# A change to a kernel

A Trainium2 kernel in Tile. Each change is traced through the code before it is run; then its result is given, and at the end why.

## The reference

~~~python
import jax, jax.numpy as jnp
from jax import lax
import numpy as np
D_MODEL = 1024
BATCH = 1
SEQ = 512
DEPTH = 2
N_META = 16
D_CONV = D_MODEL
CONV_WIDTH = 31
D_RWKV = D_MODEL
HEAD_SIZE = 64
N_RWKV_HEADS = D_RWKV // HEAD_SIZE
RANK_W = 64
RANK_A = 64
RANK_G = 128
D_FF = 2816
LN_EPS = 1e-5
GN_EPS = 64e-5
ALPHA = (2 * DEPTH) ** 0.25
BETA = (8 * DEPTH) ** -0.25
RWKV_COLS = 3 * D_RWKV + RANK_W + RANK_A + RANK_G
N_IN = 2 * D_CONV + RWKV_COLS + 2 * D_MODEL
kernel_name = "hybrid_conformer_rwkv7_macaron_deepnorm"
def _layer_norm(x, g, b, eps=LN_EPS):
    xf = x.astype(jnp.float32)
    mu = jnp.mean(xf, axis=-1, keepdims=True)
    var = jnp.mean(jnp.square(xf - mu), axis=-1, keepdims=True)
    y = (xf - mu) * lax.rsqrt(var + eps)
    return (y * g.astype(jnp.float32) + b.astype(jnp.float32)).astype(x.dtype)
def _swiglu(x, wg, wu, wd):
    return (jax.nn.silu(x @ wg) * (x @ wu)) @ wd
def _shift(z):
    return jnp.pad(z, ((0, 0), (1, 0), (0, 0)))[:, :-1]
def _conv_branch(glu_a, glu_b, conv_w, conv_b, ln_g, ln_b, wo):
    u = glu_a * jax.nn.sigmoid(glu_b)
    kern = conv_w[:, None, :].astype(u.dtype)
    u = lax.conv_general_dilated(u, kern, window_strides=(1,),
                                 padding=[(CONV_WIDTH - 1, 0)],
                                 dimension_numbers=("NWC", "WIO", "NWC"),
                                 feature_group_count=D_CONV) + conv_b
    u = jax.nn.silu(_layer_norm(u, ln_g, ln_b))
    return u @ wo
def _rwkv7_scan(r, decay, k, v, kk, a):
    B, L, H, N = r.shape
    xs = tuple(jnp.moveaxis(t, 1, 0) for t in (r, decay, k, v, kk, a))
    def step(S, inp):
        r_t, w_t, k_t, v_t, kk_t, a_t = inp
        sa = jnp.einsum("bhvk,bhk->bhv", S, -kk_t)
        S = (S * w_t[:, :, None, :]
             + sa[..., None] * (kk_t * a_t)[:, :, None, :]
             + v_t[..., None] * k_t[:, :, None, :])
        y = jnp.einsum("bhvk,bhk->bhv", S, r_t)
        return S, y
    S0 = jnp.zeros((B, H, N, N), jnp.float32)
    _, ys = lax.scan(step, S0, xs)
    return jnp.moveaxis(ys, 0, 1)
def _rwkv_branch(zr, time_mix, w0, w_up, a0, a_up, g_up, k_k, k_a, r_k, lnx_g, lnx_b, wo):
    B, L, _ = zr.shape
    H, N = N_RWKV_HEADS, HEAD_SIZE
    zr = zr + (_shift(zr) - zr) * time_mix
    r, k, v, zw, za, zg = jnp.split(
        zr, np.cumsum([D_RWKV, D_RWKV, D_RWKV, RANK_W, RANK_A]).tolist(), axis=-1)
    w = -jax.nn.softplus(-(w0 + jnp.tanh(zw) @ w_up)) - 0.5
    decay = jnp.exp(-jnp.exp(w.astype(jnp.float32)))
    a = jax.nn.sigmoid(a0 + za @ a_up)
    g = jax.nn.sigmoid(zg) @ g_up
    kk = (k * k_k).reshape(B, L, H, N).astype(jnp.float32)
    kk = kk / jnp.maximum(jnp.linalg.norm(kk, axis=-1, keepdims=True), 1e-12)
    k = k * (1.0 + (a - 1.0) * k_a)
    hd = lambda t: t.reshape(B, L, H, N).astype(jnp.float32)
    rh, kh, vh, ah = hd(r), hd(k), hd(v), hd(a)
    y = _rwkv7_scan(rh, decay.reshape(B, L, H, N), kh, vh, kk, ah)
    mu = jnp.mean(y, axis=-1, keepdims=True)
    var = jnp.mean(jnp.square(y - mu), axis=-1, keepdims=True)
    y = ((y - mu) * lax.rsqrt(var + GN_EPS)).reshape(B, L, D_RWKV)
    y = y * lnx_g.astype(jnp.float32) + lnx_b.astype(jnp.float32)
    bonus = jnp.sum(rh * kh * r_k.astype(jnp.float32), axis=-1, keepdims=True) * vh
    y = (y + bonus.reshape(B, L, D_RWKV)).astype(zr.dtype) * g
    return y @ wo
def _mixer(x, w_in, time_mix, conv_w, conv_b, conv_ln_g, conv_ln_b, conv_wo,
           w0, w_up, a0, a_up, g_up, k_k, k_a, r_k, lnx_g, lnx_b, rwkv_wo, w_out):
    z = x @ w_in
    glu_a, glu_b, zr, gate_c, gate_r = jnp.split(
        z, np.cumsum([D_CONV, D_CONV, RWKV_COLS, D_MODEL]).tolist(), axis=-1)
    yc = _conv_branch(glu_a, glu_b, conv_w, conv_b, conv_ln_g, conv_ln_b, conv_wo)
    yr = _rwkv_branch(zr, time_mix, w0, w_up, a0, a_up, g_up, k_k, k_a, r_k,
                      lnx_g, lnx_b, rwkv_wo)
    h = jax.nn.sigmoid(gate_c) * yc + jax.nn.sigmoid(gate_r) * yr
    return h @ w_out
def setup_inputs(seed: int = 0) -> dict:
    key = jax.random.key(seed)
    ks = iter(jax.random.split(key, 40))
    nrm = lambda shape, s: jax.random.normal(next(ks), shape, jnp.float32) * s
    gain = lambda shape: 1.0 + nrm(shape, 0.02)
    D, F, Ld = D_MODEL, D_FF, DEPTH
    return {
        "x": nrm((BATCH, SEQ, D), 1.0),
        "meta_tokens": nrm((N_META, D), 1.0),
        "ln1_g": gain((Ld, D)), "ln1_b": nrm((Ld, D), 0.02),
        "ffn1_wg": nrm((Ld, D, F), D ** -0.5),
        "ffn1_wu": nrm((Ld, D, F), D ** -0.5),
        "ffn1_wd": nrm((Ld, F, D), F ** -0.5 * BETA),
        "w_in": nrm((Ld, D, N_IN), D ** -0.5),
        "time_mix": jax.random.uniform(next(ks), (Ld, RWKV_COLS), jnp.float32),
        "conv_w": nrm((Ld, CONV_WIDTH, D_CONV), CONV_WIDTH ** -0.5),
        "conv_b": nrm((Ld, D_CONV), 0.02),
        "conv_ln_g": gain((Ld, D_CONV)), "conv_ln_b": nrm((Ld, D_CONV), 0.02),
        "conv_wo": nrm((Ld, D_CONV, D), D_CONV ** -0.5),
        "w0": jax.random.uniform(next(ks), (Ld, D_RWKV), jnp.float32, -6.0, 1.0),
        "w_up": nrm((Ld, RANK_W, D_RWKV), 0.5 * RANK_W ** -0.5),
        "a0": nrm((Ld, D_RWKV), 0.1),
        "a_up": nrm((Ld, RANK_A, D_RWKV), RANK_A ** -0.5),
        "g_up": nrm((Ld, RANK_G, D_RWKV), RANK_G ** -0.5),
        "k_k": 0.85 + nrm((Ld, D_RWKV), 0.02),
        "k_a": gain((Ld, D_RWKV)),
        "r_k": nrm((Ld, N_RWKV_HEADS, HEAD_SIZE), 0.1),
        "lnx_g": gain((Ld, D_RWKV)), "lnx_b": nrm((Ld, D_RWKV), 0.02),
        "rwkv_wo": nrm((Ld, D_RWKV, D), D_RWKV ** -0.5),
        "w_out": nrm((Ld, D, D), D ** -0.5 * BETA),
        "ln2_g": gain((Ld, D)), "ln2_b": nrm((Ld, D), 0.02),
        "ffn2_wg": nrm((Ld, D, F), D ** -0.5),
        "ffn2_wu": nrm((Ld, D, F), D ** -0.5),
        "ffn2_wd": nrm((Ld, F, D), F ** -0.5 * BETA),
        "ln3_g": gain((Ld, D)), "ln3_b": nrm((Ld, D), 0.02),
    }
def reference(x, meta_tokens, ln1_g, ln1_b, ffn1_wg, ffn1_wu, ffn1_wd, w_in, time_mix,
              conv_w, conv_b, conv_ln_g, conv_ln_b, conv_wo, w0, w_up, a0, a_up, g_up,
              k_k, k_a, r_k, lnx_g, lnx_b, rwkv_wo, w_out, ln2_g, ln2_b,
              ffn2_wg, ffn2_wu, ffn2_wd, ln3_g, ln3_b):
    B = x.shape[0]
    meta = jnp.broadcast_to(meta_tokens.astype(x.dtype)[None], (B, N_META, D_MODEL))
    h = jnp.concatenate([meta, x], axis=1)
    for l in range(DEPTH):
        h = _layer_norm(ALPHA * h + 0.5 * _swiglu(h, ffn1_wg[l], ffn1_wu[l], ffn1_wd[l]),
                        ln1_g[l], ln1_b[l])
        m = _mixer(h, w_in[l], time_mix[l], conv_w[l], conv_b[l], conv_ln_g[l],
                   conv_ln_b[l], conv_wo[l], w0[l], w_up[l], a0[l], a_up[l], g_up[l],
                   k_k[l], k_a[l], r_k[l], lnx_g[l], lnx_b[l], rwkv_wo[l], w_out[l])
        h = _layer_norm(ALPHA * h + m, ln2_g[l], ln2_b[l])
        h = _layer_norm(ALPHA * h + 0.5 * _swiglu(h, ffn2_wg[l], ffn2_wu[l], ffn2_wd[l]),
                        ln3_g[l], ln3_b[l])
    return h[:, N_META:]
_drawn_inputs = setup_inputs
def setup_inputs(seed=0):
    import zlib
    import numpy as np
    out = dict(_drawn_inputs(seed))
    spreads = {}
    factors = {'conv_b': 8.0,
     'conv_ln_g': 8.0,
     'conv_ln_b': 8.0,
     'w_up': 8.0,
     'a0': 8.0,
     'k_k': 8.0,
     'k_a': 8.0,
     'lnx_g': 8.0,
     'lnx_b': 8.0}
    for name, (base, spread) in spreads.items():
        noise = np.random.default_rng([zlib.crc32(name.encode()), seed]).standard_normal(out[name].shape)
        drawn = base * np.exp(spread * noise) if base else spread * noise
        out[name] = __import__('jax').numpy.asarray(drawn.astype(out[name].dtype))
    for name, factor in factors.items():
        out[name] = (out[name] * factor).astype(out[name].dtype)
    return out
~~~

## The kernel

This version passes the check below. Parts that the changes do not touch are left out, as marked.

~~~python
from contextlib import ExitStack
import concourse.bass as bass
import concourse.tile as tile
from concourse import mybir
from concourse.masks import make_identity
F32 = mybir.dt.float32
F32R = mybir.dt.float32r
AF = mybir.ActivationFunctionType
ALU = mybir.AluOpType
AX = mybir.AxisListType
PSUM = bass.MemoryType.PSUM
DRAM = bass.MemoryType.DRAM
P = 128
D = 1024
KT = D // P
SEQ = 512
NM = 16
T = NM + SEQ
DEPTH = 2
F = 2816
FT = F // P
FH = FT // 2
TAPS = 31
HS = 64
C = 64
NCH = SEQ // C
LN_EPS = 1e-5
GN_EPS = 64e-5
ALPHA = (2 * DEPTH) ** 0.25
DECAY = 0.6065306597126334
# ... lines 31 to 37 stand in the diff
VECS = ["ln1_g", "ln1_b", "conv_b", "conv_ln_g", "conv_ln_b", "w0", "a0", "k_k", "k_a",
        "r_k", "lnx_g", "lnx_b", "ln2_g", "ln2_b", "ln3_g", "ln3_b"]
class Trunk:
    def __init__(self, ctx, tc, ins, out):
        self.ctx, self.tc, self.nc, self.d, self.out = ctx, tc, tc.nc, ins, out
    def nosync(self, later, earlier):
# ... lines 44 to 47 left out
    def split(self, x, hi, lo):
        self.nc.scalar.copy(hi, x)
        self.nc.vector.tensor_tensor(lo, x, hi.bitcast(F32), op=ALU.subtract)
    def wunit(self, *srcs, dst=None):
        srcs = [s if isinstance(s, tuple) else (slice(0, P), s) for s in srcs]
        kt = srcs[0][1].shape[1]
        raw = self.wp.tile([P, KT, P], F32, name="w_raw", bufs=WB[0])
        if dst is None:
            pool, bufs = self.wring[self.wi % len(self.wring)]
            self.wi += 1
            dst = [pool.tile([P, KT, P], F32R, name=x, bufs=bufs) for x in ("w_hi", "w_lo")]
        hi, lo = dst
        for r, src in srcs:
            self.nc.sync.dma_start(out=raw[r, :kt], in_=src)
        self.split(raw[:, :kt], hi[:, :kt], lo[:, :kt])
        return hi, lo
# ... lines 64 to 83 stand in the diff
        for k in range(nk):
            for j, (a, b) in enumerate(((hi, xh), (hi, xl), (lo, xh))):
                self.nc.tensor.matmul(pm, a[:, k, :], b[:, xk + k, s],
                                      start=first and k == 0 and j == 0,
                                      stop=last and k == nk - 1 and j == 2)
    def halves(self, x, t0, n):
        return x[:, t0:t0 + 2 * n].rearrange("p (h n) -> p h n", h=2)
    def mac(self, pm, w, x, t0, n, nk, wk=0, xk=0, first=True, last=True):
        hi, lo = w
        xh, xl = x
        nc = self.nc
        for k in range(nk):
            for j, (a, b) in enumerate(((hi, xh), (hi, xl), (lo, xh))):
                for h in range(2):
                    s = t0 + h * n
                    nc.tensor.matmul(
                        pm[:, h, :n], a[:, wk + k, :], b[:, xk + k, s:s + n],
                        start=first and k == 0 and j == 0,
                        stop=last and k == nk - 1 and j == 2)
    def setup(self):
        nc, tc, ctx = self.nc, self.tc, self.ctx
        cp = self.cp = ctx.enter_context(tc.tile_pool(name="const", bufs=1))
        self.lp = ctx.enter_context(tc.tile_pool(name="layer", bufs=2))
        self.wp = ctx.enter_context(tc.tile_pool(name="weights", bufs=3))
# ... lines 108 to 146 left out
        self.xh = cp.tile([P, KT, T], F32R, name="xh")
        self.xl = cp.tile([P, KT, T], F32R, name="xl")
# ... lines 149 to 151 left out
    def load_x(self):
        nc, tc = self.nc, self.tc
        with tc.tile_pool(name="xin", bufs=1) as xp, \
                tc.tile_pool(name="xin_ps", bufs=3, space=PSUM) as pp:
# ... lines 156 to 162 left out
            for o in range(KT):
                ps = pp.tile([P, 2, 512], F32, name="ps")
                cs = slice(o * P, (o + 1) * P)
                nc.tensor.transpose(ps[:, 0, 0:NM], meta[:, cs], self.ident[:NM, :NM])
                for i in range(4):
                    t0 = NM + (i % 2) * P if i < 2 else (i % 2) * P
# ... lines 169 to 174 left out
    def layer_vectors(self, l):
        nc, tc, lp = self.nc, self.tc, self.lp
        with tc.tile_pool(name=f"vec{l}", bufs=1) as vp, \
                tc.tile_pool(name=f"vec_ps{l}", bufs=2, space=PSUM) as pp:
# ... lines 179 to 189 left out
            vec = lp.tile([P, P], F32, name="vec")
            ps = pp.tile([P, 512], F32, name="ps")
            nc.tensor.transpose(ps[:, 0:P], nat, self.ident)
            nc.tensor.transpose(ps[:, P:P + 26], tmn, self.ident[:26, :26])
            nc.scalar.copy(vec, ps[:, :P])
            tm = lp.tile([P, 26], F32, name="tm")
            nc.scalar.copy(tm, ps[:, P:P + 26])
            omtm = lp.tile([P, 26], F32, name="omtm")
            nc.vector.tensor_scalar(omtm, tm, -1.0, 1.0, op0=ALU.mult, op1=ALU.add)
            ps = pp.tile([P, 512], F32, name="ps")
            for o in range(KT):
                nc.tensor.transpose(ps[:, o * TAPS:(o + 1) * TAPS], cwn[:, o * P:(o + 1) * P],
                                    self.ident[:TAPS, :TAPS])
            cw = lp.tile([P, KT, TAPS], F32, name="cw")
            nc.scalar.copy(cw.rearrange("p o t -> p (o t)"), ps[:, :KT * TAPS])
            v8 = lambda x: vec[:, VECS.index(x) * KT:(VECS.index(x) + 1) * KT]
            nkk = lp.tile([P, KT], F32, name="nkk")
            nc.vector.tensor_scalar_mul(nkk, v8("k_k"), -1.0)
            omka = lp.tile([P, KT], F32, name="omka")
            nc.vector.tensor_scalar(omka, v8("k_a"), -1.0, 1.0,
                                    op0=ALU.mult, op1=ALU.add)
# ... lines 211 to 220 stand in the diff
        mean = st()
        nc.tensor.matmul(mean[:, :n], self.ones, ssum[:, s], start=True, stop=True)
        sqs = []
        for g in range(2):
            ks = slice(4 * g, 4 * g + 4)
            mb = mean[:, None, :n].to_broadcast([P, 4, n])
            nc.vector.tensor_tensor(yh[:, ks], yh[:, ks], mb, op=ALU.subtract)
            sq = pool.tile([P, 4, 264], F32, name="ln_sq", bufs=2)
            nc.scalar.activation(sq[:, :, :n], yh[:, ks], AF.Square)
            sqs.append(sq)
        for sq in sqs:
            nc.vector.tensor_tensor(sq[:, 0:2, :n], sq[:, 0:2, :n], sq[:, 2:4, :n], op=ALU.add)
        sq = sqs[0]
        nc.vector.tensor_tensor(sq[:, 0:2, :n], sq[:, 0:2, :n], sqs[1][:, 0:2, :n], op=ALU.add)
        nc.vector.tensor_tensor(sq[:, 0, :n], sq[:, 0, :n], sq[:, 1, :n], op=ALU.add)
        var = st()
        nc.tensor.matmul(var[:, :n], self.ones, sq[:, 0, :n], start=True, stop=True)
        rstd = pool.tile([P, 264], F32, name="ln_rstd", bufs=2)
# ... lines 239 to 246 stand in the diff
                continue
            hi, lo = dst[0][:, o, s], dst[1][:, o, s]
            if silu:
                nc.scalar.activation(z, z, AF.Silu, bias=b)
                self.split(z, hi, lo)
            else:
                nc.scalar.activation(hi, z, AF.Identity, bias=b)
                nc.vector.scalar_tensor_tensor(lo, z, b, hi.bitcast(F32),
                                               op0=ALU.add, op1=ALU.subtract)
    def add_sum(self, ssum, y, o, s):
        if o == 1:
            self.nc.vector.tensor_tensor(ssum[:, s], y[:, 0, s], y[:, 1, s], op=ALU.add)
        elif o > 1:
            self.nc.vector.tensor_tensor(ssum[:, s], ssum[:, s], y[:, o, s], op=ALU.add)
    def residual(self, y, o, s):
        for part in self.x:
# ... lines 263 to 324 stand in the diff
            a = t0 + i * P
            ot = pool.tile([P, D], F32, name="ot", bufs=2)
            for g in range(2):
                ps = mm()
                for o in range(4):
                    nc.tensor.transpose(ps[:, o * P:(o + 1) * P], y[:, 4 * g + o, a:a + P],
# ... lines 331 to 337 stand in the diff
        self.w_in = self.d["w_in"][l].rearrange("(k p) c -> p k c", p=P)
        dram = lambda name, shape: self.dp.tile(shape, F32, name=f"{name}{l}")
        self.ys = dram("yscr", [D, T])
        self.cs = dram("cscr", [D, T])
        self.bs = dram("bscr", [D, T])
        self.gs = dram("gscr", [2 * D, T])
        self.us = dram("uscr", [D, T])
        self.ds, self.as_, self.ggs = dram("dscr", [D, T]), dram("ascr", [D, T]), dram("ggscr", [D, T])
# ... lines 346 to 398 stand in the diff
    def tv(self, x):
        return self.halves(x, 0, T // 2)
    def pv(self, pm):
        return pm[:, :, :T // 2]
    def token_mix(self, pm, i, out):
        nc = self.nc
        e = self.e1[self.e1i]
        self.e1i ^= 1
        nc.scalar.activation(self.halves(e, 1, T // 2), self.pv(pm), AF.Copy,
                             scale=self.tm[:, i:i + 1])
        nc.vector.scalar_tensor_tensor(self.tv(out), self.pv(pm), self.omtm[:, i:i + 1],
# ... lines 410 to 416 stand in the diff
        def lowrank(w, x, o, r):
            pm = self.mm()
            for j, (a, b) in enumerate(((0, 0), (0, 1), (1, 0))):
                for h in range(2):
                    nc.tensor.matmul(pm[:, h, :T // 2], w[a][r, o, :],
                                     x[b][r, h * (T // 2):(h + 1) * (T // 2)],
# ... lines 423 to 429 stand in the diff
        for o in range(KT):
            for (_, r), bias, dst in zip(up, ("w0", "a0"), (self.ds, self.as_)):
                pm = lowrank(w, x, o, r)
                t = self.tmp()
# ... lines 434 to 440 stand in the diff
        w = self.wunit(d["g_up"][self.l].rearrange("r (o c) -> r o c", c=P))
        for o in range(KT):
            pm = lowrank(w, x, o, slice(0, P))
            t = self.tmp()
            nc.vector.tensor_copy(self.tv(t), self.pv(pm))
            nc.sync.dma_start(out=self.ggs[o * P:(o + 1) * P, :], in_=t)
        self.sb = mp.tile([P, NCH, 4, 2 * C], F32, name="sb")
        self.ut = mp.tile([P, NCH * 4, C], F32, name="ut")
# ... lines 449 to 459 left out
    def glu_b(self, ct):
        pb = self.proj(8 + ct)
        self.glu_s = self.tmp("glus", 1)
        self.nc.scalar.activation(self.tv(self.glu_s), self.pv(pb), AF.Sigmoid)
    def glu_a(self, ct):
        nc = self.nc
        pa = self.proj(ct)
        nc.vector.tensor_tensor(self.tv(self.glu_s), self.pv(pa), self.tv(self.glu_s), op=ALU.mult)
        nc.sync.dma_start(out=self.us[ct * P:(ct + 1) * P, :], in_=self.glu_s)
        with self.tc.high_priority(offset=-CONV_LATE):
            self.conv(ct)
    def conv(self, ct):
        nc, cvp = self.nc, self.cvp
# ... lines 473 to 485 left out
    def gate(self, o):
        pg = self.proj(50 + o if o < KT else 42 + o - KT)
        s = self.tmp("glus", 1)
        self.nc.scalar.activation(self.tv(s), self.pv(pg), AF.Sigmoid)
        a = self.t0
        self.nc.sync.dma_start(out=self.gs[o * P:(o + 1) * P, a:], in_=s[:, a:])
    def prep(self, q):
        Q = {"G": [], "FB": [], "v": [],
             "pc": self.mp.tile([P, 4, NCH + 1], F32, name="pc", bufs=2)}
        for p in range(2):
            self.prep_pair(q, p, Q)
        return Q
    def prep_pair(self, q, p, Q):
        nc, mp = self.nc, self.mp
        pc = Q["pc"]
        i = 2 * q + p
        cs = slice(i * P, (i + 1) * P)
        chunks = lambda x: x[:, NM:].rearrange("p (c t) -> p c t", t=C)
        G = mp.tile([P, 2, 2, T], F32, name="G", bufs=4)
        FB = mp.tile([P, 2 * T], F32, name="FB", bufs=2)
# ... lines 506 to 519 left out
        tr = pn[:, 1, NM:NM + 10]
# ... lines 521 to 583 left out
    def sm(self, name):
        return self.pp.tile([P, 512], F32, name=name, bufs=1)
    def scores(self, q, Q):
        nc, mp = self.nc, self.mp
        G, FB, SB = Q["G"], Q["FB"], self.sb
        tr = self.sm("tr")
# ... lines 590 to 596 left out
        ps = [self.sc(), self.sc()]
# ... lines 598 to 637 left out
    def inverse(self, q, Q):
        nc, mp = self.nc, self.mp
        N = NCH * 4
# ... lines 641 to 676 left out
        for g in range(2):
# ... lines 678 to 682 left out
            for u in range(2):
# ... lines 684 to 694 left out
                for b0 in range(1, 4):
                    w = C - NM * b0
                    ps = self.sc()
# ... lines 698 to 704 left out
    def scan(self, q, Q):
        nc, mp = self.nc, self.mp
        G, SB, pc = Q["G"], self.sb, Q["pc"]
        hc = lambda x: x.rearrange("p (h v) -> p h v", h=4)
        def new_state():
            return mp.tile([P, 4, HS], F32, name="sv", bufs=2)
        tr = self.sm("tr")
# ... lines 712 to 744 left out
        for c in range(NCH):
            cs = slice(NM + c * C, NM + (c + 1) * C)
            hs = lambda h, w=C: slice(h * w, (h + 1) * w)
            gh = mp.tile([P, 512], F32, name="gh", bufs=2)
            tr = self.sm("tr")
# ... lines 750 to 752 left out
            tr = self.sm("tr")
# ... lines 754 to 756 left out
            ps = self.sc()
# ... lines 758 to 761 left out
            ps = self.sc()
# ... lines 763 to 792 left out
    def group_norm(self, y, np_, m):
        nc, mp = self.nc, self.mp
        g = 4 * m
        yv = y.rearrange("p m h v -> p (m h) v")
        st = mp.tile([P, 16], F32, name="gn_st", bufs=2)
# ... lines 798 to 802 left out
        nc.vector.tensor_tensor(yv, yv, sb, op=ALU.subtract)
# ... lines 804 to 808 left out
        nc.vector.tensor_tensor(yv, yv, sb, op=ALU.mult)
    def post(self, q, Q):
        nc, mp = self.nc, self.mp
        ysb, y0 = Q["y"]
        self.group_norm(ysb, P, NCH // 2)
        if y0 is not None:
            self.group_norm(y0, NM, 1)
        a = self.t0
        for p in range(2):
            i = 2 * q + p
            cs = slice(i * P, (i + 1) * P)
            for g, (b, e) in enumerate(((a, NM + 2 * P), (NM + 2 * P, T))):
                bon, gg, yf = (mp.tile([P, NM + 2 * P], F32, name=x, bufs=1)[:, 0:e - b]
                               for x in ("bon", "gg", "yf"))
                nc.sync.dma_start(out=gg, in_=self.ggs[cs, b:e])
                nc.sync.dma_start(out=bon, in_=self.bs[cs, b:e])
                pt = self.sm("tr")
                if g == 0 and y0 is not None:
                    nc.tensor.transpose(pt[:, 0:NM], y0[:, 0, 2 * p:2 * p + 2, :],
                                        self.ident[:NM, :NM])
                for j in range(2):
                    o = NM + (2 * g + j) * P - b
                    nc.tensor.transpose(pt[:, o:o + P], ysb[:, 2 * g + j, 2 * p:2 * p + 2, :],
                                        self.ident)
                nc.scalar.activation(yf, pt[:, 0:e - b], AF.Identity,
                                     bias=self.v1("lnx_b", i), scale=self.v1("lnx_g", i))
# ... lines 835 to 937 stand in the diff
        "ln2_g", "ln2_b", "ffn2_wg", "ffn2_wu", "ffn2_wd", "ln3_g", "ln3_b"]
def kernel(**inputs):
    import numpy as _np
    import concourse.bacc as _bacc
    from concourse.bass_utils import run_bass_kernel_spmd as _run
# ... lines 943 to 950 left out
    with tile.TileContext(nc) as tc, ExitStack() as ctx:
        Trunk(ctx, tc, aps, out).run()
    r = _run(nc, [arrays], core_ids=[0])
    return r.results[0]["out_0_dram"]
~~~

## The check

Each version is built for the chip and then run in the instruction-level simulator with its race detector on. The run must end, and the outputs must be finite and agree with the reference within bounds. A version can fail by a data race, a semaphore race, a deadlock, NaN or inf, wrong values, a read of memory that it has not written, or a refusal by the build. The simulator fills memory that was never written with NaN and refuses most reads of bytes that still belong to an earlier tile. Tile gives a tile its slot at its first write; tiles of one tag take their slots in the order in which the code first writes them, while other ready work may be reordered; a deadlock over slots is found when the kernel is built. The race detector takes semaphore waits and drains, with what follows from them, as order. Queue order serves between TensorE's matmuls and transposes, except in the row-tile case below; on another engine it does not order a compute instruction's write after an earlier compute instruction's read, whatever the distance. It also counts as data races, when nothing orders them, two engines on one PSUM bank and 32-partition quadrant, reads included; two matmuls from different row tiles of one tiling mode into one bank and quadrant; and two Pool instructions in which different Q7 cores both read or both write the same 16 partitions, the cores being counted from each operand's start partition. A wait on an engine's compute instruction covers its earlier compute instructions. Most reads of SBUF or PSUM bytes last written under another tensor's name are refused, padding included.

## Change 1, to the kernel above

~~~diff
--- before.py
+++ after.py
@@ -31,7 +31,7 @@
 REUSE = "tile"
 WB = (2, 2)
 XW, XF = 2, 2
-HEAD, TAIL, JTAIL = 2, 2, 4
+TAIL, JTAIL = 2, 4
 B4 = 4
 FILL = (2, 2, (6, 6, 9, 2), (1, 1, 1, 2))
 CONV_LATE = 4000
@@ -64,20 +64,24 @@
     def ring(self, *more):
         self.wring = [x for x in ((self.wp, WB[1]),) + more for _ in range(x[1])]
         self.wi = 0
-    def stream(self, jobs, head=0, tail=0, between=None):
+    def stream(self, jobs, tail=0, between=None):
         def run(js):
-            ws = [load() for load, half in js]
+            ws = [load() for load, mac, evac in js]
             for h in range(2):
                 if h == 1 and js is end and between is not None:
                     between()
-                for w, (load, half) in zip(ws, js):
-                    half(w, h)
+                for w, (load, mac, evac) in zip(ws, js):
+                    evac(h, mac(w, h))
         end = jobs[len(jobs) - tail:]
-        if head:
-            run(jobs[:head])
-        for job in jobs[head:len(jobs) - tail]:
+        for job in jobs[:len(jobs) - tail]:
             run([job])
         run(end)
+    def enter(self, name, **kw):
+        pool = self.tc.tile_pool(name=name, bufs=1, reuse_waits=REUSE, **kw)
+        return pool, pool.__enter__()
+    @staticmethod
+    def leave(pool):
+        pool.__exit__(None, None, None)
     def mac1(self, pm, w, x, s, nk, xk=0, first=True, last=True):
         hi, lo = w
         xh, xl = x
@@ -211,10 +215,10 @@
         self.layers.append((vec, tm, omtm, cw, nkk, omka))
     def use_layer(self, l):
         self.vec, self.tm, self.omtm, self.cw, self.nkk, self.omka = self.layers[l]
-    def v1(self, name, o):
+    def v1(self, name, o, vec=None):
         i = VECS.index(name) * KT + o
-        return self.vec[:, i:i + 1]
-    def layer_norm(self, h, y, ssum, t0, n, gname, bname, pool, st, dst, silu=False):
+        return (self.vec if vec is None else vec)[:, i:i + 1]
+    def layer_norm(self, h, y, ssum, t0, n, gname, bname, pool, st, dst, vec, silu=False):
         nc = self.nc
         s = slice(t0 + h * n, t0 + (h + 1) * n)
         yh = y[:, :, s]
@@ -239,8 +243,8 @@
         nc.scalar.activation(rstd[:, :n], var[:, :n], AF.Sqrt, bias=self.eps[:, 0:1])
         nc.vector.reciprocal(rstd[:, :n], rstd[:, :n])
         for o in range(KT):
-            z, b = yh[:, o], self.v1(bname, o)
-            nc.vector.scalar_tensor_tensor(z, z, self.v1(gname, o), rstd[:, :n],
+            z, b = yh[:, o], self.v1(bname, o, vec)
+            nc.vector.scalar_tensor_tensor(z, z, self.v1(gname, o, vec), rstd[:, :n],
                                            op0=ALU.mult, op1=ALU.mult)
             if dst is None:
                 nc.scalar.activation(z, z, AF.Identity, bias=b)
@@ -263,62 +267,85 @@
             self.nc.vector.scalar_tensor_tensor(
                 y[:, o, s], part[:, o, s].bitcast(F32), ALPHA, y[:, o, s],
                 op0=ALU.mult, op1=ALU.add)
-    def ffn(self, l, which, t0, n, gname, bname, final=False):
+    def ffn(self, l, which, t0, n, gname, bname, pre, final=False):
         nc, tc = self.nc, self.tc
         wg = self.d[f"ffn{which}_wg"][l].rearrange("(k p) c -> p k c", p=P)
         wu = self.d[f"ffn{which}_wu"][l].rearrange("(k p) c -> p k c", p=P)
         wd = self.d[f"ffn{which}_wd"][l].rearrange("(k p) c -> p k c", p=P)
-        with tc.tile_pool(name=f"ffn{l}{which}", bufs=1, reuse_waits=REUSE) as fp, \
-                tc.tile_pool(name=f"ffn_ps{l}{which}", bufs=1, space=PSUM, reuse_waits=REUSE) as pp:
-            self.ring(*self.wx, (fp, XF))
-            y = fp.tile([P, KT, T], F32, name="y")
-            ssum = fp.tile([P, T], F32, name="ssum")
-            hh, hl = (fp.tile([P, FH, T], F32R, name=x) for x in ("hh", "hl"))
-            tok = [slice(t0 + h * n, t0 + (h + 1) * n) for h in range(2)]
-            def mm(name="mm", bufs=6):
-                return pp.tile([P, 512], F32, name=name, bufs=bufs)
-            def st():
-                return mm("st", 2)
-            def up(fc, f):
-                cs = slice(fc * P, (fc + 1) * P)
-                def half(w, h):
-                    s = tok[h]
-                    pg, pu = mm(), mm()
-                    self.mac1(pg[:, :n], w[0], self.x, s, KT)
-                    self.mac1(pu[:, :n], w[1], self.x, s, KT)
-                    g = fp.tile([P, 264], F32, name="g", bufs=3)[:, :n]
-                    nc.scalar.activation(g, pg[:, :n], AF.Silu)
-                    nc.vector.tensor_tensor(g, g, pu[:, :n], op=ALU.mult)
-                    self.split(g, hh[:, f, s], hl[:, f, s])
-                return lambda: (self.wunit(wg[:, :, cs]), self.wunit(wu[:, :, cs])), half
-            def down(fh, o):
-                cs = slice(o * P, (o + 1) * P)
-                cuts = (0, 6), (6, FH)
-                def half(w, h):
-                    s = tok[h]
-                    pd = mm()
-                    for wi, (a, b) in zip(w, cuts):
-                        self.mac1(pd[:, :n], wi, (hh, hl), s, b - a, a, a == 0, b == FH)
-                    yv = y[:, o, s]
-                    if fh == 0:
-                        nc.scalar.mul(yv, pd[:, :n], 0.5)
-                        self.residual(y, o, s)
-                    else:
-                        nc.vector.scalar_tensor_tensor(yv, pd[:, :n], 0.5, yv,
-                                                       op0=ALU.mult, op1=ALU.add)
-                        self.add_sum(ssum, y, o, s)
-                return lambda: [self.wunit(wd[:, fh * FH + a:fh * FH + b, cs])
-                                for a, b in cuts], half
-            jobs = []
-            for fh in range(2):
-                jobs += [up(fh * FH + f, f) for f in range(FH)]
-                jobs += [down(fh, o) for o in range(KT)]
-            def norm(h):
-                self.layer_norm(h, y, ssum, t0, n, gname, bname, fp, st, None if final else self.x)
-            self.stream(jobs, HEAD, TAIL, lambda: norm(0))
-            norm(1)
-            if final:
-                self.store(y, t0, n, fp, mm)
+        ppool, pp = self.enter(f"ffn_ps{l}{which}", space=PSUM)
+        tok = [slice(t0 + h * n, t0 + (h + 1) * n) for h in range(2)]
+        def mm(name="mm", bufs=6):
+            return pp.tile([P, 512], F32, name=name, bufs=bufs)
+        def st():
+            return mm("st", 2)
+        def up(fc, f):
+            cs = slice(fc * P, (fc + 1) * P)
+            def load():
+                return self.wunit(wg[:, :, cs]), self.wunit(wu[:, :, cs])
+            def mac(w, h):
+                ps = mm(), mm()
+                for i in range(2):
+                    self.mac1(ps[i][:, :n], w[i], self.x, tok[h], KT)
+                return ps
+            def evac(h, ps):
+                g = fp.tile([P, 264], F32, name="g", bufs=3)[:, :n]
+                nc.scalar.activation(g, ps[0][:, :n], AF.Silu)
+                nc.vector.tensor_tensor(g, g, ps[1][:, :n], op=ALU.mult)
+                self.split(g, hh[:, f, tok[h]], hl[:, f, tok[h]])
+            return load, mac, evac
+        def down(fh, o):
+            cs = slice(o * P, (o + 1) * P)
+            cuts = (0, 6), (6, FH)
+            def load():
+                return [self.wunit(wd[:, fh * FH + a:fh * FH + b, cs]) for a, b in cuts]
+            def mac(w, h):
+                pd = mm()
+                for wi, (a, b) in zip(w, cuts):
+                    self.mac1(pd[:, :n], wi, (hh, hl), tok[h], b - a, a, a == 0, b == FH)
+                return pd
+            def evac(h, pd):
+                yv = y[:, o, tok[h]]
+                if fh == 0:
+                    nc.scalar.mul(yv, pd[:, :n], 0.5)
+                    self.residual(y, o, tok[h])
+                else:
+                    nc.vector.scalar_tensor_tensor(yv, pd[:, :n], 0.5, yv,
+                                                   op0=ALU.mult, op1=ALU.add)
+                    self.add_sum(ssum, y, o, tok[h])
+            return load, mac, evac
+        jobs = []
+        for fh in range(2):
+            jobs += [up(fh * FH + f, f) for f in range(FH)]
+            jobs += [down(fh, o) for o in range(KT)]
+        self.ring(*self.wx)
+        ws = [load() for load, mac, evac in jobs[:2]]
+        ps = [jobs[0][1](ws[0], 0)]
+        pre(st)
+        ps.append(jobs[1][1](ws[1], 0))
+        fpool, fp = self.enter(f"ffn{l}{which}")
+        self.wring += [(fp, XF)] * XF
+        y = fp.tile([P, KT, T], F32, name="y")
+        ssum = fp.tile([P, T], F32, name="ssum")
+        hh, hl = (fp.tile([P, FH, T], F32R, name=x) for x in ("hh", "hl"))
+        for j in range(2):
+            jobs[j][2](0, ps[j])
+        for j in range(2):
+            jobs[j][2](1, jobs[j][1](ws[j], 1))
+        vec = self.vec
+        def norm(h, st=st):
+            self.layer_norm(h, y, ssum, t0, n, gname, bname, fp, st,
+                            None if final else self.x, vec)
+        self.stream(jobs[2:], TAIL, lambda: norm(0))
+        def rest(st):
+            norm(1, st)
+            self.leave(fpool)
+        if not final:
+            self.leave(ppool)
+            return rest
+        norm(1)
+        self.store(y, t0, n, fp, mm)
+        self.leave(ppool)
+        self.leave(fpool)
     def store(self, y, t0, n, pool, mm):
         nc = self.nc
         for i in range(SEQ // P):
@@ -331,7 +358,7 @@
                                         self.ident)
                 (nc.vector.tensor_copy, nc.scalar.copy)[g](ot[:, g * 512:(g + 1) * 512], ps)
             nc.sync.dma_start(out=self.out[0, i * P:(i + 1) * P, :], in_=ot)
-    def mixer(self, l, last, more):
+    def mixer(self, l, last, pre, more):
         nc, tc = self.nc, self.tc
         self.l, self.last = l, last
         self.t0, self.n = (NM, SEQ // 2) if last else (0, T // 2)
@@ -346,53 +373,60 @@
         self.ms = dram("mscr", [4, NCH * 4, C, C])
         self.ms0 = dram("mscr0", [4, 4, NM, NM])
         self.xs0 = dram("xscr0", [4, 4, NM, NM])
-        cv = tc.tile_pool(name=f"conv{l}", bufs=1)
-        self.cvp = cv.__enter__()
+        ppool, self.pp = self.enter(f"mix_ps{l}", space=PSUM)
+        self.ring()
+        first = [(self.load_in(c), self.mm()) for c in (40, 41)]
+        self.mac1(first[0][1][:, 0, :T // 2], first[0][0], self.x, slice(0, T // 2), KT)
+        pre(lambda: self.sm("tr"))
+        self.mac1(first[1][1][:, 0, :T // 2], first[1][0], self.x, slice(0, T // 2), KT)
+        for w, pm in first:
+            self.mac1(pm[:, 1, :T // 2], w, self.x, slice(T // 2, T), KT)
+        cpool, self.cvp = self.enter(f"conv{l}")
         self.cu = []
         for i in range(2):
             u = self.cvp.tile([P, TAPS - 1 + T], F32, name=f"cu{i}")
             nc.vector.memset(u[:, 0:TAPS - 1], 0.0)
             self.cu.append(u)
-        with tc.tile_pool(name=f"mix{l}", bufs=1) as mp, \
-                tc.tile_pool(name=f"mix_ps{l}", bufs=1, space=PSUM) as pp:
-            self.mp, self.pp = mp, pp
-            self.mixer_begin()
-            fill = []
-            for ct in range(KT):
-                fill += [lambda ct=ct: self.glu_b(ct), lambda ct=ct: self.glu_a(ct)]
-            fill += [lambda o=o: self.gate(o) for o in range(2 * KT)]
-            def filler(n):
-                for _ in range(min(n, len(fill))):
-                    fill.pop(0)()
-            Q = self.prep(0)
-            for _ in self.scores(0, Q):
+        mpool, self.mp = self.enter(f"mix{l}")
+        self.mixer_begin([pm for w, pm in first])
+        fill = []
+        for ct in range(KT):
+            fill += [lambda ct=ct: self.glu_b(ct), lambda ct=ct: self.glu_a(ct)]
+        fill += [lambda o=o: self.gate(o) for o in range(2 * KT)]
+        def filler(n):
+            for _ in range(min(n, len(fill))):
+                fill.pop(0)()
+        Q = self.prep(0)
+        for _ in self.scores(0, Q):
+            pass
+        self.inverse(0, Q)
+        filler(FILL[0])
+        N = self.prep(1)
+        filler(FILL[1])
+        for q in range(4):
+            scores = self.scores(q + 1, N) if q < 3 else iter(())
+            for _ in self.scan(q, Q):
+                next(scores, None)
+            for _ in scores:
                 pass
-            self.inverse(0, Q)
-            filler(FILL[0])
-            N = self.prep(1)
-            filler(FILL[1])
-            for q in range(4):
-                scores = self.scores(q + 1, N) if q < 3 else iter(())
-                for _ in self.scan(q, Q):
-                    next(scores, None)
-                for _ in scores:
-                    pass
-                if q < 3:
-                    self.inverse(q + 1, N)
-                self.post(q, Q)
-                filler(FILL[2][q])
-                Q, N = N, self.prep(q + 2) if q < 2 else None
-                filler(FILL[3][q])
-        cv.__exit__(None, None, None)
-        wx = more(l + 1)
-        self.mixer_end()
-        return wx
+            if q < 3:
+                self.inverse(q + 1, N)
+            self.post(q, Q)
+            filler(FILL[2][q])
+            Q, N = N, self.prep(q + 2) if q < 2 else None
+            filler(FILL[3][q])
+        self.leave(mpool)
+        self.leave(ppool)
+        self.leave(cpool)
+        return self.mixer_end(more(l + 1))
     def mm(self):
         return self.pp.tile([P, 2, 512], F32, name="mm", bufs=2)
     def sc(self):
         return self.pp.tile([P, 512], F32, name="sc", bufs=2)
+    def load_in(self, col):
+        return self.wunit(self.w_in[:, :, col * P:(col + 1) * P])
     def proj(self, col):
-        w = self.wunit(self.w_in[:, :, col * P:(col + 1) * P])
+        w = self.load_in(col)
         pm = self.mm()
         self.mac(pm, w, self.x, 0, T // 2, KT)
         return pm
@@ -410,7 +444,7 @@
                                        self.tv(e[:, 0:T]), op0=ALU.mult, op1=ALU.add)
     def tmp(self, name="tmp", bufs=3, dt=F32):
         return self.mp.tile([P, T], dt, name=name, bufs=bufs)
-    def mixer_begin(self):
+    def mixer_begin(self, zs):
         nc, mp, d = self.nc, self.mp, self.d
         up = [(d["w_up"], slice(0, 64)), (d["a_up"], slice(64, P))]
         w = self.wunit(*((r, u[self.l].rearrange("r (o c) -> r o c", c=P)) for u, r in up))
@@ -423,7 +457,7 @@
                                      start=j == 0, stop=j == 2)
             return pm
         z = self.tmp()
-        self.token_mix(self.proj(40), 24, z)
+        self.token_mix(zs[0], 24, z)
         nc.scalar.activation(z[0:64, :], z[0:64, :], AF.Tanh)
         x = self.tmp("kp", 1, F32R), self.tmp("k2", 1, F32R)
         self.split(z, *x)
@@ -434,7 +468,7 @@
                 nc.scalar.activation(self.tv(t), self.pv(pm), AF.Sigmoid, bias=self.v1(bias, o))
                 nc.sync.dma_start(out=dst[o * P:(o + 1) * P, :], in_=t)
         z = self.tmp()
-        self.token_mix(self.proj(41), 25, z)
+        self.token_mix(zs[1], 25, z)
         nc.scalar.activation(z, z, AF.Sigmoid)
         x = self.tmp("a", 1, F32R), self.tmp("pinv", 1, F32R)
         self.split(z, *x)
@@ -835,103 +869,111 @@
                 nc.vector.tensor_tensor(yf, yf, bon, op=ALU.add)
                 nc.vector.tensor_tensor(yf, yf, gg, op=ALU.mult)
                 nc.sync.dma_start(out=self.ys[cs, b:e], in_=yf)
-    def mixer_end(self):
+    def mixer_end(self, wx):
         nc, tc, l = self.nc, self.tc, self.l
         t0, n = self.t0, self.n
         s = slice(t0, t0 + 2 * n)
-        with tc.tile_pool(name=f"join{l}", bufs=1, reuse_waits=REUSE) as jp, \
-                tc.tile_pool(name=f"join_ps{l}", bufs=1, space=PSUM, reuse_waits=REUSE) as pp:
-            big = lambda: jp.tile([P, KT, T], F32, name="big", bufs=2)
-            parts = lambda: (jp.tile([P, KT, T], F32R, name="bh", bufs=2),
-                             jp.tile([P, KT, T], F32R, name="bl", bufs=2))
-            tok = [slice(t0 + h * n, t0 + (h + 1) * n) for h in range(2)]
-            self.ring(*self.wx)
-            def mm(name="mm", bufs=6):
-                return pp.tile([P, 512], F32, name=name, bufs=bufs)
-            def st():
-                return mm("st", 2)
-            def gated(g0, wname, x, h, first):
-                wo = self.d[wname][l].rearrange("(k p) c -> p k c", p=P)
-                for o in range(KT):
-                    g = jp.tile([P, T], F32, name="g", bufs=2)
-                    nc.sync.dma_start(out=g[:, s], in_=self.gs[(g0 + o) * P:(g0 + o + 1) * P, s])
-                    w = self.wunit(wo[:, :, o * P:(o + 1) * P])
-                    for i in tok:
-                        po = mm()[:, :n]
-                        self.mac1(po, w, x, i, KT)
-                        gv, hv = g[:, i], h[:, o, i]
-                        if first:
-                            nc.vector.tensor_tensor(hv, gv, po, op=ALU.mult)
-                        else:
-                            nc.vector.tensor_tensor(gv, gv, po, op=ALU.mult)
-                            nc.vector.tensor_tensor(hv, hv, gv, op=ALU.add)
-            cv = big()
-            ssum = jp.tile([P, T], F32, name="ssum", bufs=1)
-            csv = self.cs.rearrange("(o p) t -> p o t", p=P)
+        jpool, jp = self.enter(f"join{l}")
+        ppool, pp = self.enter(f"join_ps{l}", space=PSUM)
+        big = lambda: jp.tile([P, KT, T], F32, name="big", bufs=2)
+        parts = lambda: (jp.tile([P, KT, T], F32R, name="bh", bufs=2),
+                         jp.tile([P, KT, T], F32R, name="bl", bufs=2))
+        tok = [slice(t0 + h * n, t0 + (h + 1) * n) for h in range(2)]
+        self.ring(*self.wx)
+        def mm(name="mm", bufs=6):
+            return pp.tile([P, 512], F32, name=name, bufs=bufs)
+        def st():
+            return mm("st", 2)
+        def gated(g0, wname, x, h, first):
+            wo = self.d[wname][l].rearrange("(k p) c -> p k c", p=P)
             for o in range(KT):
-                nc.sync.dma_start(out=cv[:, o, s], in_=csv[:, o, s])
-                self.add_sum(ssum, cv, o, s)
-            yr = parts()
-            yrv = self.ys.rearrange("(o p) t -> p o t", p=P)
-            for o in range(KT):
-                raw = jp.tile([P, T], F32, name="yraw", bufs=1)
-                nc.sync.dma_start(out=raw[:, s], in_=yrv[:, o, s])
-                self.split(raw[:, s], yr[0][:, o, s], yr[1][:, o, s])
-            yc = parts()
-            for i in range(2):
-                self.layer_norm(i, cv, ssum, t0, n, "conv_ln_g", "conv_ln_b", jp, st, yc, silu=True)
-            h = big()
-            gated(0, "rwkv_wo", yr, h, True)
-            y = big()
-            for o in range(KT):
-                nc.scalar.mul(y[:, o, s], self.xh[:, o, s].bitcast(F32), ALPHA)
-                nc.vector.scalar_tensor_tensor(
-                    y[:, o, s], self.xl[:, o, s].bitcast(F32), ALPHA, y[:, o, s],
-                    op0=ALU.mult, op1=ALU.add)
-            gated(KT, "conv_wo", yc, h, False)
-            hp = parts()
-            for o in range(KT):
-                self.split(h[:, o, s], hp[0][:, o, s], hp[1][:, o, s])
-            wl = [x.rearrange("p k t -> p (k t)") for x in parts()]
-            wo = self.d["w_out"][l].rearrange("(k p) c -> p k c", p=P)
-            ssum = jp.tile([P, T], F32, name="ssum", bufs=1)
-            def out(o):
-                def load():
-                    dst = None
-                    if o >= KT - JTAIL:
-                        a = (o - KT + JTAIL) * KT * P
-                        dst = [x[:, a:a + KT * P].rearrange("p (k c) -> p k c", c=P) for x in wl]
-                    return self.wunit(wo[:, :, o * P:(o + 1) * P], dst=dst)
-                def half(w, i):
+                g = jp.tile([P, T], F32, name="g", bufs=2)
+                nc.sync.dma_start(out=g[:, s], in_=self.gs[(g0 + o) * P:(g0 + o + 1) * P, s])
+                w = self.wunit(wo[:, :, o * P:(o + 1) * P])
+                for i in tok:
                     po = mm()[:, :n]
-                    self.mac1(po, w, hp, tok[i], KT)
-                    nc.vector.tensor_tensor(y[:, o, tok[i]], y[:, o, tok[i]], po, op=ALU.add)
-                    self.add_sum(ssum, y, o, tok[i])
-                return load, half
-            def norm(i):
-                self.layer_norm(i, y, ssum, t0, n, "ln2_g", "ln2_b", jp, st, self.x)
-            self.stream([out(o) for o in range(KT)], 0, JTAIL, lambda: norm(0))
-            norm(1)
+                    self.mac1(po, w, x, i, KT)
+                    gv, hv = g[:, i], h[:, o, i]
+                    if first:
+                        nc.vector.tensor_tensor(hv, gv, po, op=ALU.mult)
+                    else:
+                        nc.vector.tensor_tensor(gv, gv, po, op=ALU.mult)
+                        nc.vector.tensor_tensor(hv, hv, gv, op=ALU.add)
+        cv = big()
+        ssum = jp.tile([P, T], F32, name="ssum", bufs=1)
+        csv = self.cs.rearrange("(o p) t -> p o t", p=P)
+        for o in range(KT):
+            nc.sync.dma_start(out=cv[:, o, s], in_=csv[:, o, s])
+            self.add_sum(ssum, cv, o, s)
+        yr = parts()
+        yrv = self.ys.rearrange("(o p) t -> p o t", p=P)
+        for o in range(KT):
+            raw = jp.tile([P, T], F32, name="yraw", bufs=1)
+            nc.sync.dma_start(out=raw[:, s], in_=yrv[:, o, s])
+            self.split(raw[:, s], yr[0][:, o, s], yr[1][:, o, s])
+        yc = parts()
+        for i in range(2):
+            self.layer_norm(i, cv, ssum, t0, n, "conv_ln_g", "conv_ln_b", jp, st, yc,
+                            self.vec, silu=True)
+        h = big()
+        gated(0, "rwkv_wo", yr, h, True)
+        y = big()
+        for o in range(KT):
+            nc.scalar.mul(y[:, o, s], self.xh[:, o, s].bitcast(F32), ALPHA)
+            nc.vector.scalar_tensor_tensor(
+                y[:, o, s], self.xl[:, o, s].bitcast(F32), ALPHA, y[:, o, s],
+                op0=ALU.mult, op1=ALU.add)
+        gated(KT, "conv_wo", yc, h, False)
+        hp = parts()
+        for o in range(KT):
+            self.split(h[:, o, s], hp[0][:, o, s], hp[1][:, o, s])
+        wl = [x.rearrange("p k t -> p (k t)") for x in parts()]
+        wo = self.d["w_out"][l].rearrange("(k p) c -> p k c", p=P)
+        ssum = jp.tile([P, T], F32, name="ssum", bufs=1)
+        def out(o):
+            def load():
+                dst = None
+                if o >= KT - JTAIL:
+                    a = (o - KT + JTAIL) * KT * P
+                    dst = [x[:, a:a + KT * P].rearrange("p (k c) -> p k c", c=P) for x in wl]
+                return self.wunit(wo[:, :, o * P:(o + 1) * P], dst=dst)
+            def mac(w, i):
+                po = mm()[:, :n]
+                self.mac1(po, w, hp, tok[i], KT)
+                return po
+            def evac(i, po):
+                nc.vector.tensor_tensor(y[:, o, tok[i]], y[:, o, tok[i]], po, op=ALU.add)
+                self.add_sum(ssum, y, o, tok[i])
+            return load, mac, evac
+        def norm(i, st=st):
+            self.layer_norm(i, y, ssum, t0, n, "ln2_g", "ln2_b", jp, st, self.x, self.vec)
+        self.stream([out(o) for o in range(KT)], JTAIL, lambda: norm(0))
+        self.leave(ppool)
+        def rest(st):
+            norm(1, st)
+            self.leave(jpool)
+        return wx, rest
     def run(self, stages=None):
         self.setup()
         for l in range(DEPTH):
             self.layer_vectors(l)
         self.load_x()
         def more(l):
-            wx = self.tc.tile_pool(name=f"wx{l}", bufs=1, reuse_waits=REUSE)
-            self.wx = [(wx.__enter__(), XW)]
-            return wx
-        wx = more(0)
+            pool, p = self.enter(f"wx{l}")
+            self.wx = [(p, XW)]
+            return pool
+        wx, rest = more(0), lambda st: None
         for l in range(DEPTH):
             last = l == DEPTH - 1
             self.use_layer(l)
-            self.ffn(l, 1, 0, T // 2, "ln1_g", "ln1_b")
-            wx.__exit__(None, None, None)
-            self.ring()
-            wx = self.mixer(l, last, more)
+            rest = self.ffn(l, 1, 0, T // 2, "ln1_g", "ln1_b", rest)
+            def before_mixer(st, rest=rest, wx=wx):
+                rest(st)
+                self.leave(wx)
+            wx, rest = self.mixer(l, last, before_mixer, more)
             t0, n = (NM, SEQ // 2) if last else (0, T // 2)
-            self.ffn(l, 2, t0, n, "ln3_g", "ln3_b", final=last)
-        wx.__exit__(None, None, None)
+            rest = self.ffn(l, 2, t0, n, "ln3_g", "ln3_b", rest, final=last)
+        self.leave(wx)
 _INS = ["x", "meta_tokens", "ln1_g", "ln1_b", "ffn1_wg", "ffn1_wu", "ffn1_wd", "w_in",
         "time_mix", "conv_w", "conv_b", "conv_ln_g", "conv_ln_b", "conv_wo", "w0", "w_up",
         "a0", "a_up", "g_up", "k_k", "k_a", "r_k", "lnx_g", "lnx_b", "rwkv_wo", "w_out",
~~~

### Trace

1. Hunks in order.
 - `HEAD` goes. `stream` takes `(load, mac, evac)` jobs. `enter`/`leave` open and close pools by hand with `reuse_waits=REUSE`.
 - `v1` and `layer_norm` gain `vec`.
 - `ffn` opens PSUM first, loads two jobs, calls `pre(st)`, then opens its SBUF pool. It returns `rest`, which is norm 1 plus closing the pool.
 - `mixer` opens `mix_ps`, multiplies columns 40 and 41 around `pre`, then opens conv and mix.
 - `mixer_begin(zs)` takes these two PSUM tiles.
 - `mixer_end` returns `wx, rest`. `run` threads both.

2. Pool nesting, SBUF. Layer 0: wx0, ffn01. `ffn` returns with ffn01 open. `before_mixer` runs `rest` (norm 1, leave ffn01), then `self.leave(wx)`. Next come conv0 and mix0, left as mix0, then conv0. `more(1)` opens wx1, then join0. In ffn 2, `pre` leaves join0 before `self.enter(f"ffn{l}{which}")`. Layer 1's ffn 1 leaves ffn02 before opening ffn11, and its `before_mixer` leaves ffn11, then wx1. The defaults `rest=rest, wx=wx` bind before reassignment. The end leaves `ppool`, `fpool`, then wx2. Within SBUF every close is last-in-first-out, and no old large pool is open beside its successor, so the peak does not grow.

3. Pool nesting, PSUM. ffn_ps leaves before mix_ps enters, mix_ps before join_ps, join_ps before ffn_ps. Each is alone. ffn_ps holds 6 + 2 = 8 banks, as before; mix_ps keeps its tags. Across spaces the order is not nested: `leave(ppool)` comes between mpool and cpool, and jpool is left while ffn_ps stays open. Does a close need one order over both spaces? SBUF and PSUM are separate memories and nothing printed ties their addresses together. The builder's own check is not visible, so a small risk stays.

4. Does a first matmul read x before it is written? In `ffn`, `jobs[0][1](ws[0], 0)` reads `tok[0]`. Layer 0: x comes from `load_x`, and `pre` is the empty lambda. Layer 0 ffn 2 has t0=0, n=264 and reads [0,264), written by the join's `norm(0)` over the same range. Layer 1 ffn 1: [0,264) again, from ffn02. Layer 1 ffn 2: t0=16, n=256, [16,272), as the last mixer's `self.t0, self.n`. The second half is read only after `pre`. In `mixer`, `slice(0, T // 2)` is [0,264), matching ffn 1's norm 0; `slice(T // 2, T)` follows `pre`. The values are right everywhere, and the accesses are traced in that order, so the dependencies follow.

5. Does `rest` overwrite x still needed? Norm 1 writes only half 1 of xh/xl. Readers of the old half 1 are the up macs and `residual`, all traced earlier. In the join, y was seeded from x before. Closed.

6. Which vectors does a late norm use? `use_layer(1)` precedes the `rest` of ffn02. `vec = self.vec` was taken inside ffn 2 of layer 0, so `v1(gname, o, vec)` takes layer 0's ln3. The join's `rest` reads `self.vec` within its own layer's ffn 2. The `layer` pool has bufs=2 and two `vec` tiles, so layer 0's is intact.

7. `st` inside the late norms. In `ffn`, `pre(st)` uses tag `st` of the open ffn_ps, two slots. In `mixer` it is `self.sm("tr")`, bufs=1: `mean` then `var`. The last read of `mean` is the second group's subtract. The matmul into `var` needs `sq`, made after both subtracts. One slot suffices. `[P, 512]` covers n=264, and each instruction has a single PSUM tensor input.

8. Accumulation in `first`. The tiles are [P, 2, 512], so `pm[:, 0]` and `pm[:, 1]` are different 2 KiB banks. mac1 starts at k=0, j=0 and stops at k=7, j=2: 24 matmuls per bank. The Trainium skill's PSUM page says a starting matmul clears bits only in its own bank, so half 1 opening late leaves half 0 alone. The norm matmuls between them go to `tr`'s bank.

9. mm slots in `mixer_begin`. `mm` has bufs=2 and both are held by `first`. `token_mix(zs[0], ...)` frees one. Then 16 `lowrank` calls each take an mm while zs[1] remains held until `self.token_mix(zs[1], 25, z)`. Can this lock? With a strict rotation the second lowrank tile would need the slot of zs[1]. Its reader writes the later `z = self.tmp()`, whose tag must first be written after sixteen `t` tiles, a cycle. Slots are however given from the free pool at first write: lowrank 1 takes the slot of zs[0], its Sigmoid frees it, lowrank 2 takes it again, through 16, then zs[1] is consumed. One slot turning over is slow but has no cycle.

10. Weight slots. Mixer: `ring()` gives wp twice, so 40 and 41 take both. The third wunit, for w_up/a_up, waits on column 40's half-1 matmuls, traced before it. ffn: the ring is wp, wp, wx, wx; two up jobs need 4 units and use exactly these. After `self.wring += [(fp, XF)] * XF` there are 6 entries and `wi`=4, so the next two units go to fp, then wp. wp's earlier tiles are freed by the h=1 macs, already traced. `w_raw` frees at each split. No cycle.

11. PSUM slots at the ffn opening: job 0 takes 2 mm, job 1 takes 2, job 0 h=1 takes 2, making 6. Job 1 h=1 takes 2 after evac of job 0. The evac writes `g` and `hh` in bytes of the closed jp or earlier fp. Their waits reach at most to norm 1, whose matmuls need only `st` and SBUF. No return edge.

12. Closures. `evac` uses `fp, hh, hl`, bound before the first `jobs[j][2](0, ps[j])`. `down`'s mac runs only in `stream`. Job 0 and 1 h=1 run before `jobs[2:]`, so all 22 up and 16 down jobs run once per half. In `stream`, `evac(h, mac(w, h))` matches both signatures, and `between` runs before h=1 of the tail, after all h=0 sums. The join with JTAIL=4 writes ssum half 0 through o=7 before `norm(0)`.

13. conv, mix and mix_ps now carry `reuse_waits=REUSE`. ffn and join already used this mode when taking over bytes from join and mixer tiles, with differing tile sizes; each first write waits on overlapped tiles. A two-bank mm over single-bank ffn tiles has two such owners. The conv work of lowered priority precedes its release all the same.

14. Weighing. No stale value, uncovered read or cyclic wait was found. The riskiest new access is the hold of zs[1] over sixteen lowrank tiles in two mm slots, closed by allocation from the free pool after `token_mix(zs[0], ...)`. The remaining doubt is the cross-space order of closing pools and the slot policy. The forecast is a pass.

Verdict before the run: it passes the check (chance of passing: 80 in 100).

### Result

The version passed the check.

## Why change 1 passed

A near version gave wrong values:

~~~text
output 0 (1, 512, 1024): relative error 4.451e-02 (under 2e-2 is asked for); farthest at (0, 472, 169): -0.4100489914417267 for -0.7864810228347778
~~~

From that version to this one:

~~~diff
--- before.py
+++ after.py
@@ -216,8 +216,8 @@
     def use_layer(self, l):
         self.vec, self.tm, self.omtm, self.cw, self.nkk, self.omka = self.layers[l]
-    def v1(self, name, o):
+    def v1(self, name, o, vec=None):
         i = VECS.index(name) * KT + o
-        return self.vec[:, i:i + 1]
-    def layer_norm(self, h, y, ssum, t0, n, gname, bname, pool, st, dst, silu=False):
+        return (self.vec if vec is None else vec)[:, i:i + 1]
+    def layer_norm(self, h, y, ssum, t0, n, gname, bname, pool, st, dst, vec, silu=False):
         nc = self.nc
         s = slice(t0 + h * n, t0 + (h + 1) * n)
@@ -244,6 +244,6 @@
         nc.vector.reciprocal(rstd[:, :n], rstd[:, :n])
         for o in range(KT):
-            z, b = yh[:, o], self.v1(bname, o)
-            nc.vector.scalar_tensor_tensor(z, z, self.v1(gname, o), rstd[:, :n],
+            z, b = yh[:, o], self.v1(bname, o, vec)
+            nc.vector.scalar_tensor_tensor(z, z, self.v1(gname, o, vec), rstd[:, :n],
                                            op0=ALU.mult, op1=ALU.mult)
             if dst is None:
@@ -332,6 +332,8 @@
         for j in range(2):
             jobs[j][2](1, jobs[j][1](ws[j], 1))
+        vec = self.vec
         def norm(h, st=st):
-            self.layer_norm(h, y, ssum, t0, n, gname, bname, fp, st, None if final else self.x)
+            self.layer_norm(h, y, ssum, t0, n, gname, bname, fp, st,
+                            None if final else self.x, vec)
         self.stream(jobs[2:], TAIL, lambda: norm(0))
         def rest(st):
@@ -912,5 +914,6 @@
         yc = parts()
         for i in range(2):
-            self.layer_norm(i, cv, ssum, t0, n, "conv_ln_g", "conv_ln_b", jp, st, yc, silu=True)
+            self.layer_norm(i, cv, ssum, t0, n, "conv_ln_g", "conv_ln_b", jp, st, yc,
+                            self.vec, silu=True)
         h = big()
         gated(0, "rwkv_wo", yr, h, True)
@@ -944,5 +947,5 @@
             return load, mac, evac
         def norm(i, st=st):
-            self.layer_norm(i, y, ssum, t0, n, "ln2_g", "ln2_b", jp, st, self.x)
+            self.layer_norm(i, y, ssum, t0, n, "ln2_g", "ln2_b", jp, st, self.x, self.vec)
         self.stream([out(o) for o in range(KT)], JTAIL, lambda: norm(0))
         self.leave(ppool)
~~~

The pass turns on which gains and biases a delayed norm reads. For layer 0's second ffn, `norm(1)` no longer runs inside `ffn`. It runs from `rest`, called by `pre(st)` in layer 1's first ffn, after `self.use_layer(l)` has pointed `self.vec` at layer 1. `vec = self.vec`, taken while layer 0's `ffn` is still being traced, is passed to `layer_norm`, and `v1` reads it. Layer 0's tile is still live, since `lp` has bufs=2 and two `vec` tiles are made.

The near version lacked that capture, and `v1` returned `self.vec[:, i:i + 1]`. By the code, tokens 264 to 527 of layer 0's last norm then got layer 1's `ln3_g` and `ln3_b`. Every such value is finite and every access is ordered, so only the comparison can see it: relative error 4.451e-02 against 2e-2. The farthest element, position 472, is token 488 with the 16 meta tokens, inside that half. The message names no line, but the two versions differ only in this argument.

The other delayed norms stay within their layer. The join's `rest` runs in the same layer's second ffn and the first ffn's in the same layer's mixer, so `self.vec` is still right there. The rule comes from the code: a Python closure reads `self.vec` when called.

The trace in hindsight. The forecast was right. Step 6 decided it: it placed `use_layer(1)` before the `rest` of ffn02 and found the captured `vec`. Step 14 calls the hold of zs[1] the riskiest access, while the near run failed at the place step 6 had closed. Step 9 rested on how slots are chosen, and steps 3 and 13 on what the builder and `reuse_waits` do, none of it printed. The pass settles for this program that closing pools out of order across SBUF and PSUM is accepted, that sixteen lowrank tiles beside a held zs[1] do not deadlock, and that the race detector finds the reused bytes ordered. No chip run is shown.

To carry over. When a closure's work is postponed past a call that switches per-layer state on `self`, check for each value it reads whether it was bound before the switch or is looked up when the closure runs.
